# A change to a kernel

A Trainium2 kernel in raw Bass. Each change is traced through the code before it is run; then its result is given, and at the end why.

## The inputs

From the reference program:

~~~python
D_MODEL = 1024
BATCH = 1
SEQ = 256
DEPTH = 1
CONV_DIM = 512
CONV_WIDTH = 31
GLA_HEADS = 4
GLA_DK = 128
GLA_DV = 256
GLA_LOWRANK = 16
GLA_TAU = 16.0
GLA_CHUNK = 64
QK_DIM = GLA_HEADS * GLA_DK
V_DIM = GLA_HEADS * GLA_DV
N_BRANCH = 2
N_GROUPS = 4
EXPERTS_PER_GROUP = 8
N_EXPERTS = N_GROUPS * EXPERTS_PER_GROUP
TOP_K = 2
D_EXPERT = 512
EPS = 1e-6
N_MOD = 6
IN_SIZES = (2 * CONV_DIM, QK_DIM, QK_DIM, V_DIM, V_DIM, GLA_LOWRANK, N_BRANCH * D_MODEL)
IN_DIM = 2 * CONV_DIM + 2 * QK_DIM + 2 * V_DIM + GLA_LOWRANK + N_BRANCH * D_MODEL
ATTN_GROUPS = ((128, 1), (512, 4), (2048, 16))
N_ATTN_GROUPS = len(ATTN_GROUPS)
HEADS_PER_GROUP = 6
ATTN_HEADS = N_ATTN_GROUPS * HEADS_PER_GROUP
HEAD_DIM = 64
ATTN_WIDTH = ATTN_HEADS * HEAD_DIM
ATTN_OUT_WIDTH = HEADS_PER_GROUP * HEAD_DIM
REL_BUCKETS = 32
REL_MAX_DISTANCE = 2048
POOL_WINDOWS = (2, 4, 8, 16)
POOL_WIDTH = D_MODEL
POOL_GROUP = POOL_WIDTH // len(POOL_WINDOWS)
SSD_INNER = D_MODEL
SSD_HEAD_DIM = 64
def setup_inputs(seed=0):
    out = dict(first_inputs(seed))
    for name, value in second_inputs(seed + 1).items():
        if name != "x":
            out[name + "_2"] = value
    return out
def setup_inputs(seed=0):
    import zlib
    import numpy as np
    out = dict(_drawn_inputs(seed))
    spreads = {}
    factors = {'g_norm1': 3.339,
     'b_dw': 8.0,
     'g_conv_ln': 6.402,
     'b_conv_ln': 8.0,
     'b_conv_pw': 8.0,
     'b_a2': 8.0,
     'g_gla_norm': 6.684,
     'g_norm2': 2.878,
     'b_router_g': 8.0,
     'b_router_e': 8.0,
     'rel_bias_2': 7.733,
     'ln1_g_2': 3.582,
     'b_gate_2': 8.0,
     'ssd_conv_b_2': 4.74,
     'ssd_norm_w_2': 6.52,
     'ln2_g_2': 4.694,
     'ffn_conv_b_2': 4.837,
     'final_g_2': 25.873,
     'ssd_d_2': 49.206}
    for name, (base, spread) in spreads.items():
        noise = np.random.default_rng([zlib.crc32(name.encode()), seed]).standard_normal(out[name].shape)
        drawn = base * np.exp(spread * noise) if base else spread * noise
        out[name] = __import__('jax').numpy.asarray(drawn.astype(out[name].dtype))
    for name, factor in factors.items():
        out[name] = (out[name] * factor).astype(out[name].dtype)
    return out
~~~

## The kernel

This version passes the check below. Parts that the changes do not touch are left out, as marked.

~~~python
from contextlib import ExitStack
import concourse.bass as bass
from concourse import mybir
import numpy as np
F32 = mybir.dt.float32
F32R = mybir.dt.float32r
U32 = mybir.dt.uint32
ALU = mybir.AluOpType
ACT = mybir.ActivationFunctionType
AX = mybir.AxisListType.X
P = 128
S = 256
# ... lines 13 to 16 left out
SLOT = 2048
NU = 4
UNIT = 1024
WIDE = 4096
# ... lines 21 to 34 left out
    at, out = 0, {}
# ... lines 36 to 48 left out
        at, n = CONST_AT[name]
# ... lines 50 to 82 left out
        self.name, self.sem, self.at, self.count = name, None, {}, 0
    def up(self, label=None, by=1):
        self.count += by
        self.at[label] = self.count
# ... lines 87 to 105 left out
def build(nc, T, out, scratch):
    ctx = ExitStack()
    with ctx:
# ... lines 109 to 112 left out
        ARENA = 40870
        FINE = 12288
        arena = ctx.enter_context(nc.sbuf_tensor("arena", [P, ARENA], F32))
        with nc.sbuf_tensor("fine1", [P, FINE], F32R) as fine1:
            pass
        with nc.sbuf_tensor("above", [P, FINE], F32) as above:
            pass
        fine2 = ctx.enter_context(nc.sbuf_tensor("fine2", [P, FINE], F32R))
        idxb = ctx.enter_context(nc.sbuf_tensor("idxb", [P, 17], U32))
        banks = [ctx.enter_context(nc.psum_tensor(f"bank{i}", [P, 512], F32)) for i in range(8)]
        def shaped(v, *shape):
            names = "abcd"[:len(shape)]
            return v.rearrange(f"p ({' '.join(names)}) -> p {' '.join(names)}", **dict(zip(names, shape)))
        def flat(v):
            names = "abcd"[:len(v.shape) - 1]
            return v.rearrange(f"p {' '.join(names)} -> p ({' '.join(names)})")
        top = [0]
        def buf(n, *shape, at=None):
            if at is None:
                at = top[0]
                top[0] += n
            assert at + n <= ARENA, (at, n)
            v = arena[:, at:at + n]
            return shaped(v, *shape) if shape else v
        def repeat(v, n):
            return v.rearrange("p (o m) -> p o m", o=1).to_broadcast([P, n, v.shape[1]])
        def spread(v, n):
            return v.rearrange("p (m o) -> p m o", o=1).to_broadcast([P, v.shape[1], n])
        ring = [buf(SLOT) for _ in range(NS)]
        xbase = top[0]
        xT = buf(2048, 2, 1024)
        consts = buf(NCONST0)
        cols = buf(NCOLS)
        def col(name, i=0, n=1):
            at = COL_AT[name][0] + i
            return cols[:, at:at + n]
        h = buf(2048, 8, 256)
        u = buf(2048, 8, 256)
        mod = buf(64)
        am = buf(24)
        rstd = buf(256)
        rstd_of = buf(2)
        perm = buf(16, 2, 8)
        aacc_at = top[0]
        aacc = buf(1024, 2, 512)
        base = top[0]
        sq = shaped(flat(xT), 8, 256)
        consts1_at = top[0]
        consts1 = buf(NCONST1)
        cacc = buf(1024, 4, 256)
        sig = buf(1024, 4, 256)
        q_at = top[0]
        q = buf(1024, 4, 256)
        kk = buf(1024, 4, 256)
        v = buf(2048, 2, 1024)
        r = u
        gates = buf(4096, 16, 256)
        cz = buf(8 * 37, 8, 37)
        early_at = ARENA - 3 * WIDE
        assert top[0] <= early_at
        St = buf(3072, 3, 4, 256, at=early_at)
        qb = buf(1024, 4, 256, at=early_at + 3072)
        top[0] = early_at + WIDE
        scr = buf(5120)
        zp = buf(4 * 286, 4, 286)
        bcs = buf(1024, 4, 256)
        tmpm = buf(512)
        small = buf(64)
        attn = buf(1024, 2, 4, 128, at=xbase)
        kdT = buf(1024, 2, 4, 128, at=xbase + 1024)
        a1 = tmpm[:, 0:256]
        oh = shaped(flat(u)[:, 0:1152], 3, 384)
        rep = shaped(scr[:, 0:1152], 3, 384)
        lgT = shaped(scr[:, 2048:3072], 2, 512)
        lx = shaped(scr[:, 3072:4096], 2, 512)
        *es, eb, qe, ke = (scr[:, 1024 * i:1024 * i + 1024] for i in range(5))
        qf, kf, bf = flat(q), flat(kk), flat(bcs)
        dec = small[:, 0:16]
        dec3 = shaped(dec, 4, 4)
        ss = small[:, 16:24]
        rs = small[:, 24:32]
        on = shaped(scr[:, 1024:3072], 2, 1024)
        junk = tmpm[:, 256:512]
        mu = tmpm[:, 0:256]
# ... lines 197 to 203 stand in the diff
            return consts[:, at:at + n] if at < NCONST0 else consts1[:, at - NCONST0:at - NCONST0 + n]
        ident, ones, u128, before = (const(n) for n in ("ident", "ones", "u128", "before"))
        invcnt = shaped(const("invcnt"), 4, 256)
        iota = const("iota")
        down4 = const("down4")
        sel = const("sel")
        eps = col("eps")
        u64 = const("u64")
        masks = shaped(const("masks"), 7, 128).bitcast(U32)
        rtab, wa2 = col("rtab", 0, 18), col("w_a2", 0, 512)
        wr = shaped(col("w_r", 0, 288), 8, 36)
        wa1 = shaped(col("w_a1", 0, 128), 8, 16)
        wdt = shaped(col("w_dt", 0, 128), 8, 16)
        top[0] = base
        lgc = buf(256)
        rt = shaped(buf(256), 2, P)
        gm, wg, mx, oh4, t4, ex, sel8, m8, oi, o1, o2, om, ws, tmp = (rt[:, :, a:a + n] for a, n in (
            (0, 1), (1, 1), (2, 1), (4, 4), (8, 4), (12, 4), (16, 8), (24, 8), (32, 2), (40, 8), (48, 8), (56, 8), (64, 8), (72, 32)))
        comb = buf(64, 2, 32)
        mask = buf(64, 2, 32)
        rank = buf(64, 2, 32)
# ... lines 225 to 246 stand in the diff
        merged = u
        dtx = buf(32)
        dtt = buf(192)
        dx, dl, da, dcs, dd = (dtt[:, 32 * i:32 * i + 32] for i in range(5))
        an = dtt[:, 160:176]
        gate_b = [buf(2048, 8, 256) for _ in range(2)]
        zs = buf(2048, 8, 256)
        p0 = buf(8 * 264, 8, 264)
        base2 = top[0]
        q2 = buf(2304, 9, 256)
        k2 = buf(2304, 9, 256)
        vT = buf(2304, 2, 1152)
        toep = buf(18 * 256, 18, 256)
        scs = [buf(768) for _ in range(2)]
        pTs = [buf(768) for _ in range(2)]
        ya = buf(768, 2, 384)
        yaF = q2[:, 0:3, :]
        sm = buf(64)
        lsum = sm[:, 16:28]
        toep4 = toep.rearrange("p (g h) n -> p g h n", g=3)
        top[0] = base2
        over = top[0]
        top[0] = over + 768
        p1, p2 = (buf(8 * 264, 8, 264) for _ in range(2))
        pd = buf(2048, 8, 256)
        py = shaped(flat(p0)[:, 0:2048], 8, 256)
        xb = buf(12 * 259, 12, 259)
        xc = buf(3072, 12, 256)
        top[0] = over
        xT2 = buf(2048, 2, 1024)
        xd = buf(1024)
        BT = buf(256)
        S0 = buf(1024)
        ys = shaped(flat(xb)[:, 0:2048], 8, 256)
        cbm = buf(256, 2, 128)
        Lbs = [buf(512) for _ in range(2)]
        Cds = [buf(512) for _ in range(2)]
        assert top[0] <= over + 768 + 2 * 2112 + 2048
        top[0] = base2
        hidF = buf(22 * 256, 22, 256)
        NP_ = 4
        pads = [buf(2 * 258, 2, 258) for _ in range(NP_)]
        cv = [buf(512, 2, 256) for _ in range(NP_)]
        hT = buf(2048, 2, 1024)
        final_row = buf(1024)
        last_ss = buf(3)
        pieces, at_piece, loads, load_at = [], {}, [], {}
        def add_load(name, src, kt, n):
            slot = len(loads) % NS
            load_at[name] = len(loads)
            loads.append((shaped(ring[slot][:, 0:kt * n], kt, n), src))
            return loads[-1][0]
        def columns(w, c0, n):
            return w[:, c0:c0 + n].rearrange("(t p) n -> p t n", p=P)
        def add_pieces(name, w, c0, n, some=None):
            for i in some or range((n + 255) // 256):
                width = min(256, n - 256 * i)
                p = Piece(len(pieces), name, i, width)
                p.slot = add_load((name, i), columns(w, c0 + 256 * i, width), KT, width)
                at_piece[name, i] = p.n
                pieces.append(p)
        w_in, w_in2 = T["w_in"][0], T["w_in_2"][0]
        add_pieces("q", w_in, IN1["q"], 512)
        for name, n in (("k", 512), ("gt", 512), ("a", 512), ("r", 1024), ("v", 1024), ("gates", 2048)):
            add_pieces(name, w_in, IN1[name], n)
        w_pw = [add_load(("pw", i), columns(T["w_conv_pw"][0], 512 * i, 512), 4, 512) for i in range(2)]
        add_pieces("gla_o", T["w_gla_o"][0], 0, 1024)
        add_pieces("w_out", T["w_out"][0], 0, 1024)
        LOADS1, PIECES1 = len(loads), len(pieces)
        add_pieces("q2", w_in2, IN2["q"], 1152)
        add_pieces("k2", w_in2, IN2["k"], 1152)
        add_pieces("v2", w_in2, IN2["v"], 1024)
        w_v8 = add_load("v8", columns(w_in2, IN2["v"] + 1024, 128), KT, 128)
        add_pieces("pool", w_in2, IN2["pool"], 1024)
        add_pieces("z", w_in2, IN2["z"], 1024)
        add_pieces("gate0", w_in2, IN2["gates"], 1024)
        add_pieces("xbc", w_in2, IN2["xbc"], 1536)
        add_pieces("gate1", w_in2, IN2["gates"] + 1024, 1024, (0,))
        w_a = [add_load(("w_a", i), columns(T["w_a_2"][0], 512 * i, 512), 3, 512) for i in range(2)]
        w_pool = add_load("pool_w", T["pool_w_2"][0].rearrange("g (t p) n -> p (g t) n", p=P), 8, 256)
        add_pieces("gate1", w_in2, IN2["gates"] + 1024, 1024, (1, 2, 3))
        add_pieces("gate2", w_in2, IN2["gates"] + 2048, 1024)
        add_pieces("w_b", T["w_b_2"][0], 0, 1024)
        add_pieces("w_c", T["w_c_2"][0], 0, 1024)
        add_pieces("w_o", T["w_o_2"][0], 0, 1024)
        add_pieces("up", T["ffn_w_up_2"][0], 0, 5632)
        NPIECES = len(pieces)
        down = T["ffn_w_down_2"][0]
        w_down = [add_load(("down", i), down[256 * i:256 * i + 256, :].rearrange("(t p) n -> p t n", p=P), 2, 1024)
                  for i in range(11)]
        fines = (fine1, fine2)
        x_hi = [shaped(f[:, 0:2048], 8, 256) for f in fines]
        x_lo = [shaped(f[:, 2048:4096], 8, 256) for f in fines]
        w_parts = [[[f[:, 4096 + UNIT * (2 * i + j):4096 + UNIT * (2 * i + j) + UNIT] for j in range(2)] for i in range(NU)]
                   for f in fines]
        FACTOR = dict(q="u1", k="u1", gt="u1", a="u1", r="u1", v="u1", gates="u1", gla_o="og", w_out="merged1",
                      q2="u2", k2="u2", v2="u2", pool="u2", z="u2", gate0="u2", xbc="u2", gate1="u2", gate2="u2",
                      w_b="py", w_c="ys", w_o="merged2", up="u3")
        FIRST = dict(u1="q", og="gla_o", merged1="w_out", u2="q2", py="w_b", ys="w_c", merged2="w_o", u3="up")
        BEFORE = dict(og=("gates", 7), merged1=("gla_o", 3), py=("gate2", 3), ys=("w_b", 3), merged2=("w_c", 3), u3=("w_o", 3))
# ... lines 347 to 358 stand in the diff
            n = 12 * quad + i
            return n % NW, wides[n % NW].rearrange("p (e t n) -> p e t n", e=2, t=4 if i < 8 else 2), n
        def general_of(e0, i):
            n = 96 + 3 * e0 + i
            kt, cs = ((8, 512), (8, 512), (4, 1024))[i]
            at = GENERAL[n % NG]
            return at, shaped(wides[at], kt, cs), n
        x_in, consts_in, cols_in, consts1_in, oh_in = (signal(n) for n in ("x_in", "consts_in", "cols_in", "consts1_in", "oh_in"))
        consts_late, cols_late = signal("consts_late"), signal("cols_late")
        row_out, rep_out, toep_in, final_in = (signal(n) for n in ("bias_row_out", "bias_rows_out", "toep_in", "final_row_in"))
        out_written = [signal(f"out_written{i}") for i in range(4)]
        ada_in = [signal(f"ada_in{i}") for i in range(9)]
        ring_in = [signal(f"ring_in{i}") for i in range(NS)]
        wide_in = [signal(f"wide_in{i}") for i in range(NW)]
        general_in = [signal(f"general_in{i}") for i in range(NW)]
        h_in, ada_row_v, normed, scaled_v, x_lo_v, w_lo_v, out_v = (signal(n) for n in (
            "h_in", "ada_rows_by_vector", "normed", "scaled_by_vector", "x_lo", "w_lo_by_vector", "pieces_out_by_vector"))
        mod_out, logit, cum, decay_v, masked, states_out, conv, lnorm_v, o_norm, og_out = (signal(n) for n in (
            "mod_out", "decay_logits", "cumulated", "decay_by_vector", "masked", "states_out", "conv_taps",
            "layer_norm_by_vector", "o_normed", "o_gated"))
        route, gathered, hid_v, expert_v, general_v, moe_h = (signal(n) for n in (
            "routed", "gathered", "hidden_by_vector", "experts_by_vector", "general_by_vector", "moe_added"))
        dtx_v, biased, soft_v, pT_out, ya_v, dt_v, yaF_out, pooled, conv2_v, ssd_v, ssd_l, ssd_y, ssd_n, ffn_v, down_v, last_v = (
            signal(n) for n in (
                "dt_in", "scores_biased", "maxima", "weights_turned_out", "attention_out", "dt_by_vector", "attention_turned_out",
                "pooled", "conv2_by_vector", "ssd_in_by_vector", "ssd_decay_by_vector", "ssd_out", "ssd_normed", "ffn_conv",
                "down_x_lo_by_vector", "ends_by_vector"))
        cact_on, ada_row_a, sq_a, rstd_a, scaled_a, x_hi_a, w_hi_a, out_a = (signal(n) for n in (
            "cact", "ada_rows_by_scalar", "squared_by_scalar", "rms", "scaled_by_scalar", "x_hi", "w_hi", "pieces_out_by_scalar"))
        rep_on, softplus, decay_a, kd_out, lnorm_a, o_sq, o_norm_a, act_on = (signal(n) for n in (
            "bias_rows", "softplus", "decay_by_scalar", "kd_turned_out", "layer_norm_by_scalar", "o_squared", "o_normed_by_scalar", "activated"))
        uT_out, route_a, silu_a, send_out, hidT_out, expert_a, general_a = (signal(n) for n in (
            "u_turned_out", "routed_by_scalar", "silu_of_experts", "send_turned_out", "hidden_turned_out", "experts_by_scalar",
            "general_by_scalar"))
        gate_sig, exps, dt_a, py_out, xc_on, ssd_a, ssd_e, ssd_q, ffn_a, down_hi, last_a = (signal(n) for n in (
            "gates_on", "weights", "dt_by_scalar", "py_out", "xc_on", "ssd_in_by_scalar", "ssd_decay_by_scalar", "ssd_squared",
            "ffn_silu", "down_x_hi", "ends_by_scalar"))
        fills = signal("fills")
        x_turned, norm_sum, ada_sum, ada_mod, rep_made, products_of, small_made, scores, kd_turned, states, ln_sum, o_made, on_turned, conv_out = (
            signal(n) for n in ("x_turned", "norm_sum", "ada_sum", "ada_mod", "bias_rows_made", "products", "decay_in", "scores", "kd_turned",
                                "states", "layer_norm_sum", "o_made", "o_turned", "conv_out"))
        router, u_turned, gather, up_made, send_turned, hid_turned, down_made, sent, general_t = (signal(n) for n in (
            "router", "u_turned", "gather", "expert_up", "send_turned", "hidden_turned", "expert_down", "sent", "general_products"))
        late, scores2, p_turned, weighed, ya_turned, branch_out, ssd_t, ssd_y_made, down_done, h_turned = (signal(n) for n in (
            "late_columns", "scores2", "weights_turned", "weighed", "attention_turned", "branch_out", "ssd_products", "ssd_y_made",
            "down_products", "h_turned"))
        branch_v = signal("gated_branch")
        squares, perm_out, perm_in = signal("squares_added"), signal("gain_out"), signal("gain_in")
        held = {}
        def bank_of(done, label):
            return banks[held.get((done.name, label), 0)]
        def lo_done(n, half):
            return w_lo_v[n, half]
        def out_of(name):
            return out_v if name in ON_VECTOR else out_a
        def ada_slot(f):
            if f < 8:
                return f, ada_slots[f], None
            if f < 20:
                return (f - 8) % 3, ada_slots[(f - 8) % 3], f - 3 if f >= 11 else f - 8
            if f < 24:
                return (8, 2)[f % 2], ada_slots[(8, 2)[f % 2]], {20: None, 21: 19}.get(f, f - 2)
            return (f - 24) % 3, ada_slots2[(f - 24) % 3], f - 3 if f >= 27 else None
        ADA = (range(0, 4), range(4, 10), range(10, 16))
        def ada_group(j):
            return [g for g in range(3) if j in ADA[g]][0]
        def ada_row(g):
            return ada_row_v if g < 2 else ada_row_a
        def ada_source(f):
            w, c0 = (T["w_ada"][0], 512 * (f // 2)) if f < 24 else (T["w_ada_f"], 512 * (f // 2 - 12))
            return w[512 * (f % 2):512 * (f % 2) + 512, c0:c0 + 512].rearrange("(t p) n -> p t n", p=P)
        LEVEL_PIECES = (3, 3, 2, 2, 2, 2, 2)
        LEVEL_TAPS = (4, 5, 5, 5, 5, 4, 3)
        STATES_AT = 5
        SSD_PIECES = (1, 1, 1, 1, 1, 0, 0, 0)
        heads = [(ic, hh) for ic in range(2) for hh in range(6)]
        ssd_jobs = [(tc, g, hq) for tc in range(2) for g in range(2) for hq in range(2)]
        rows = 18 * 384
        def tensor_program(e):
# ... lines 438 to 450 left out
            def make_first(p, half, bank):
# ... lines 452 to 462 left out
                if half:
                    for kt in range(KT):
                        e.wait_ge(*x_lo_v[name, "tile", kt])
# ... lines 466 to 468 left out
            def make(half_at):
# ... lines 470 to 481 left out
                if first:
                    e.wait_ge(*x_lo_v[FACTOR[p.name], half])
# ... lines 484 to 496 left out
            def advance(name, n):
                for _ in range(n):
                    assert pieces[state["split"] // 2].name == name, (pieces[state["split"] // 2].name, name)
# ... lines 500 to 529 left out
            def norm(i, squares=sq):
# ... lines 531 to 535 left out
                ins.then_inc(*norm_sum.up(i))
# ... lines 537 to 658 left out
            e.wait_ge(*conv["taps"])
# ... lines 660 to 669 left out
            for tc in range(2):
                for g in range(2):
                    bank = misc(og_out, (tc, g))
# ... lines 673 to 678 left out
            e.wait_ge(*act_on["conv"])
# ... lines 680 to 712 left out
            e.matmul(bank[:, 0:256], ones, sq[:, 6, :], start=False, stop=True).then_inc(*norm_sum.up(1))
# ... lines 714 to 737 left out
            e.matmul(bank[:, 0:64], before, flat(mask), start=True, stop=False, skip_group_check=True)
            e.matmul(bank[:, 32:64], ones, mask[:, 0, :], start=False, stop=True, skip_group_check=True).then_inc(*router.up("ranks"))
            def gather_tokens(quad, gs=(0, 1)):
                for g in gs:
                    bank = take(2 + g, gathered, (quad, g))
                    for j in range(4):
                        k = 4 * g + j
                        for tc in range(2):
                            ins = e.matmul(bank[:, j * P:j * P + P], uT[:, tc, k * P:k * P + P],
# ... lines 747 to 753 left out
            for quad in range(8):
# ... lines 755 to 793 left out
                ob = [take(2 + n, (expert_a, expert_v)[n], ("ye", quad)) for n in range(2)]
                e.wait_ge(*hidT_out[quad])
                if quad == 7:
                    for k in range(4):
                        s, _, n = wide_of(quad, 8 + k)
                        slot = shaped(wides[s], 4, 1024)
# ... lines 800 to 819 left out
                for m in range(8):
                    if quad == 0 and m % 2 == 0:
                        take(4 + m // 2, moe_h, m + 1)
                    if m == 0:
                        e.wait_ge(*expert_a["ye", quad])
                    if m == 4:
                        e.wait_ge(*expert_v["ye", quad])
                    if quad == m == 0:
                        e.wait_ge(*mod_out[2])
                    ins = e.matmul(banks[4 + m // 2][:, (m % 2) * 256:(m % 2) * 256 + 256], ye[:, i, m * P:m * P + P],
# ... lines 830 to 833 left out
            with e.If_ne(reg, 0):
# ... lines 835 to 839 left out
                for e0 in range(0, NE, 2):
                    bank = banks[1 + e0 // 2 % 3]
                    if e0 >= 6:
                        e.wait_ge(*general_v["combB", e0 - 6])
# ... lines 844 to 846 left out
                    ins.then_inc(*general_t.up(("combB", e0)))
                e.wait_ge(*general_v["combB", NE - 2])
# ... lines 849 to 1100 left out
        def vector_program(e):
# ... lines 1102 to 1127 left out
            def move_out(p):
# ... lines 1129 to 1135 left out
                elif p.name == "gla_o":
# ... lines 1137 to 1143 left out
                elif p.name == "w_out":
# ... lines 1145 to 1149 left out
                elif p.name == "k2":
# ... lines 1151 to 1153 left out
                elif p.name == "w_b":
# ... lines 1155 to 1157 left out
                elif p.name == "w_c":
# ... lines 1159 to 1161 left out
                elif p.name == "w_o":
# ... lines 1163 to 1165 left out
                elif p.name == "up":
# ... lines 1167 to 1189 left out
            def low_half():
# ... lines 1191 to 1194 left out
                tt(lo, flat(p.slot[:, 4 * half:4 * half + 4, :]), hi.bitcast(F32), ALU.subtract).then_inc(*w_lo_v.up((p.n, half)))
                state["split"] += 1
                flush(NU - 1)
            def advance(name, n):
                for _ in range(2 * n):
                    assert pieces[state["split"] // 2].name == name, (pieces[state["split"] // 2].name, name)
# ... lines 1201 to 1205 left out
            def x_low(name, src, g):
# ... lines 1207 to 1209 left out
                tt(x_lo[ph][:, at, :], src[:, at, :], x_hi[ph][:, at, :].bitcast(F32), ALU.subtract).then_inc(*x_lo_v.up((name, g)))
# ... lines 1211 to 1229 left out
            def norm_split(i, name, g_col):
                ph = int(at_piece[FIRST[name], 0] >= PIECES1)
                for k in range(KT):
# ... lines 1233 to 1235 left out
                    ins.then_inc(*x_lo_v.up((name, "tile", k)))
# ... lines 1237 to 1250 left out
            def rest(k):
                e.wait_ge(*scaled_v[0, k])
                e.wait_ge(*x_hi_a["u1", "tile", k])
                tt(x_lo[0][:, k, :], u[:, k, :], x_hi[0][:, k, :].bitcast(F32), ALU.subtract).then_inc(*x_lo_v.up(("u1", "tile", k)))
# ... lines 1255 to 1305 left out
            def factors(li):
# ... lines 1307 to 1309 left out
                late, early = (slice(m, 2 * m), slice(0, m)) if li else (slice(0, 2 * m), slice(0, 2 * m))
# ... lines 1311 to 1316 left out
                tt(ko[:, :, early], kt[:, :, early], et[:, :, early], ALU.mult).then_inc(*decay_v.up(("k", li)))
            def conv_taps():
                e.wait_ge(*out_v["a", 1])
                e.wait_ge(*fills["zp"])
                for m in range(4):
                    ts(cacc[:, m, :], zp[:, m, 0:256], col("w_dw", m * 31), ALU.mult, col("b_dw", m), ALU.add).then_inc(
                        *conv.up((m, 0)))
                yield
                for j in range(1, 31):
                    for m in range(4):
                        e.wait_ge(*conv[m, j - 1])
                        stt(cacc[:, m, :], zp[:, m, j:j + 256], col("w_dw", m * 31 + j), cacc[:, m, :], ALU.mult, ALU.add).then_inc(
                            *conv.up((m, j) if j < 30 or m < 3 else "taps"))
# ... lines 1330 to 1333 left out
            for li in range(7):
# ... lines 1335 to 1355 left out
                if li == STATES_AT:
# ... lines 1357 to 1360 left out
                    tt(flat(qb), qf, eb, ALU.mult).then_inc(*decay_v.up("qb"))
# ... lines 1362 to 1404 left out
            for tc in range(2):
                for g in range(2):
                    e.wait_ge(*on_turned[tc, g])
                    e.wait_ge(*act_on["r", g])
                    for j in range(4):
                        m = 4 * g + j
                        ins = stt(r[:, m, tc * P:tc * P + P], bank_of(og_out, (tc, g))[:, j * P:j * P + P], col("g_gla_norm", m),
                                  r[:, m, tc * P:tc * P + P], ALU.mult, ALU.mult)
                    ins.then_inc(*og_out.up((tc, g)))
            e.wait_ge(*act_on["gates", 1])
            for m0 in range(0, 8, 2):
# ... lines 1416 to 1423 left out
                elif m0 < 6:
                    x_low("og", r, m0 // 2 - 1)
            e.wait_ge(*act_on["gates", 3])
# ... lines 1427 to 1514 left out
            for quad in range(8):
# ... lines 1516 to 1539 left out
                e.tensor_copy(ye[:, i, 512:1024], banks[3][:, :]).then_inc(*expert_v.up(("ye", quad)))
            with e.If_ne(reg, 0):
# ... lines 1542 to 1549 left out
                for e0 in range(0, NE, 2):
                    e.wait_ge(*general_t["combB", e0])
                    e.tensor_copy(combB[:, e0:e0 + 2, :], shaped(banks[1 + e0 // 2 % 3][:, :], 2, 256)).then_inc(
                        *general_v.up(("combB", e0)))
                e.wait_ge(*general_v["combB", NE - 2])
                for x in range(NE):
                    hb = x % 2
                    for g in range(2):
# ... lines 1558 to 1565 left out
                        tt(hv, hv, combB[:, x:x + 1, :].to_broadcast([P, 2, 256]), ALU.mult).then_inc(*general_v.up(("hid", x, g)))
# ... lines 1567 to 1765 left out
            e.wait_ge(*act_on["z", 1])
# ... lines 1767 to 1834 left out
        def scalar_program(e):
# ... lines 1836 to 1838 left out
            def move_out(p):
# ... lines 1840 to 1843 left out
                for j, ps in enumerate(one):
# ... lines 1845 to 1847 left out
                    elif p.name == "k":
                        ins = act(kk[:, m, :], ps, ACT.Copy)
                    elif p.name == "gt":
                        ins = act(sig[:, m, :], ps, ACT.Sigmoid)
                    elif p.name == "r":
                        ins = act(r[:, m, :], ps, ACT.Copy)
                    elif p.name == "gates":
                        ins = act(gates[:, m, :], ps, ACT.Copy)
                    elif p.name == "q2":
                        ins = act(q2[:, m, :], ps, ACT.Copy, scale=0.125)
                    elif p.name == "pool":
                        ins = act(p0[:, m, 8:264], ps, ACT.Copy)
                    elif p.name == "z":
                        ins = act(zs[:, m, :], ps, ACT.Copy)
                    elif p.name in ("gate0", "gate1", "gate2"):
                        i = int(p.name[4])
                        ins = act(gate_b[i % 2][:, m, :], ps, ACT.Identity, bias=col("b_gate_2", 8 * i + m))
                    elif p.name == "xbc":
# ... lines 1866 to 1868 left out
                elif p.name == "v2":
                    ins = act(vT[:, :, c:c + 256], both, ACT.Copy)
                elif p.name == "up":
# ... lines 1872 to 1885 left out
            def high_half():
# ... lines 1887 to 1892 left out
                elif at >= 2 * PIECES1:
                    e.wait_ge(*sent[7])
                hi = w_parts[int(p.n >= PIECES1)][at % NU][0][:, 0:4 * p.width]
                act(hi, flat(p.slot[:, 4 * half:4 * half + 4, :]), ACT.Copy).then_inc(*w_hi_a.up((p.n, half)))
                state["split"] += 1
                flush(NU - 1)
            def advance(name, n):
                for _ in range(2 * n):
                    assert pieces[state["split"] // 2].name == name, (pieces[state["split"] // 2].name, name)
# ... lines 1902 to 1917 left out
            def root(i):
                e.wait_ge(*norm_sum[i])
# ... lines 1920 to 2023 left out
            ins.then_inc(*act_on.up("conv"))
            e.wait_ge(*out_a["r", 3])
            for g in range(2):
                act(r[:, 4 * g:4 * g + 4, :], r[:, 4 * g:4 * g + 4, :], ACT.Silu).then_inc(*act_on.up(("r", g)))
            flush()
            e.wait_ge(*out_a["gates", 7])
            for g in range(4):
                act(gates[:, 4 * g:4 * g + 4, :], gates[:, 4 * g:4 * g + 4, :], ACT.Sigmoid).then_inc(*act_on.up(("gates", g)))
            advance("gla_o", 1)
            for g in range(2):
                e.wait_ge(*og_out[1, g])
                x_high("og", r, g)
# ... lines 2036 to 2050 left out
            for tc in range(2):
                for g in range(2):
                    e.wait_ge(*u_turned[tc, g])
                    act(shaped(uT[:, tc, :], 8, P)[:, :, 64 * g:64 * g + 64],
# ... lines 2055 to 2062 left out
            for quad in range(8):
# ... lines 2064 to 2079 left out
                act(ye[:, i, 0:512], banks[2][:, :], ACT.Copy).then_inc(*expert_a.up(("ye", quad)))
# ... lines 2081 to 2152 left out
            for g in range(2):
                act(zs[:, 4 * g:4 * g + 4, :], zs[:, 4 * g:4 * g + 4, :], ACT.Silu).then_inc(*act_on.up(("z", g)))
# ... lines 2155 to 2197 left out
            for g in range(2):
                e.wait_ge(*ssd_n["y", g])
                x_high("ys", ys, g)
            advance("w_c", 3)
            flush()
            advance("w_o", 1)
            for g in range(2):
                e.wait_ge(*out_v["w_c", 2 * g + 1])
                x_high("merged2", merged, g)
            advance("w_o", 3)
            flush()
            advance("up", 1)
            norm_rows(4, lambda pair: out_v["w_o", pair])
            norm_split(4, "u3", lambda k: col("ln2_g_2", k))
            advance("up", 5)
            for tc in range(2):
                for g in range(2):
                    e.wait_ge(*h_turned[tc, g])
                    act(hT[:, tc, 512 * g:512 * g + 512], bank_of(last_a, ("h", tc, g))[:, :], ACT.Copy).then_inc(
                        *last_a.up(("h", tc, g)))
            advance("up", 16)
            def down_high(n):
                if n % 2 == 0:
                    e.wait_ge(*ring_in[load_at["down", n // 2] % NS]["down", n // 2])
                if n < NU:
                    e.wait_ge(*products_of[NPIECES - (NU - n + 1) // 2, n % 2])
                else:
                    e.wait_ge(*down_done[n - NU])
                act(w_parts[1][(2 * NPIECES + n) % NU][0], w_down[n // 2][:, n % 2, :], ACT.Copy).then_inc(*down_hi.up(("w", n)))
            def down_x_high(i):
                at = 2 * (i % 4)
                if i < 4:
                    e.wait_ge(*products_of[NPIECES - 1, i // 2])
                else:
                    e.wait_ge(*down_done[2 * (i - 4) + 1])
                e.wait_ge(*ffn_v["hid", 11 + i])
                act(x_hi[1][:, at:at + 2, :], hidF[:, 2 * i:2 * i + 2, :], ACT.Copy).then_inc(*down_hi.up(("x", i)))
            down_high(0)
            flush(1)
            down_high(1)
            down_x_high(0)
            flush()
            for i in range(11):
                if i:
                    down_x_high(i)
                    down_high(2 * i)
                    down_high(2 * i + 1)
            act(last_ss[:, 2:3], eps, ACT.Sqrt)
            for tc in range(2):
                e.wait_ge(*last_v["y", tc, 1])
                e.activation(xT[:, tc, :], hT[:, tc, :], ACT.Square, bias=0.0, scale=1.0,
                             accum_out=last_ss[:, tc:tc + 1]).then_inc(*last_a.up(("sq", tc)))
                e.wait_ge(*last_a["sq", tc])
                act(last_ss[:, tc:tc + 1], last_ss[:, tc:tc + 1], ACT.Sqrt, bias=eps, scale=1.0 / D).then_inc(
                    *last_a.up(("rms", tc)))
        def gpsimd_program(e):
            e.memset(cz[:, :, :], 0.0).then_inc(*fills.up("cz"))
            e.memset(a1[0:17, :], 1.0).then_inc(*fills.up("a1"))
            e.memset(zp[:, :, 0:30], 0.0).then_inc(*fills.up("zp"))
            e.wait_ge(*row_out[0])
            e.wait_ge(*scores[2, 1])
            e.dma_start(bass.AP(scratch.tensor, 0, [[rows, P], [1, rows]]),
                        bass.AP(scratch.tensor, P * rows, [[0, P], [1, rows]])).then_inc(*rep_out.up(0, 16))
            e.wait_ge(*moe_h[7])
            e.memset(p0[:, :, 0:8], 0.0).then_inc(*fills.up("p0"))
            e.wait_ge(*yaF_out[1])
            e.memset(p1[:, :, 0:8], 0.0)
            e.memset(p2[:, :, 0:8], 0.0).then_inc(*fills.up("p12"))
            e.memset(xb[:, :, 0:3], 0.0).then_inc(*fills.up("xb"))
            e.wait_ge(*out_v["w_c", 3])
            for i in range(NP_):
                e.memset(pads[i][:, :, 0:2], 0.0).then_inc(*fills.up(("ffn", i)))
        def sync_program(e):
            def ada(j):
                for f in (2 * j, 2 * j + 1):
# ... lines 2273 to 2280 stand in the diff
            def load(name, n=1):
                for i in range(n):
                    label = (name, first[name]) if name in first else name
                    at = load_at[label]
                    prior = at - NS
                    if prior >= 0 and not LOADS1 <= at < LOADS1 + NS:
                        kind = names[prior]
                        if kind in at_piece:
                            e.wait_ge(*lo_done(at_piece[kind], 1))
                        elif kind[0] == "down":
                            e.wait_ge(*down_v["w", 2 * kind[1] + 1])
                        else:
                            e.wait_ge(*fp32_done(kind))
                    elif prior >= 0:
                        e.wait_ge(*sent[7])
                    slot, src = loads[at]
                    e.dma_start(slot, src).then_inc(*ring_in[at % NS].up(label, 16))
                    if name in first:
                        first[name] += 1
            names = list(load_at)
            first = {n[0]: 0 for n in names if isinstance(n, tuple)}
            def fp32_done(kind):
                if kind == "v8":
                    return late["v8"]
                if kind == "pool_w":
                    return branch_out["pool", 3]
                if kind[0] == "pw":
                    return conv_out[4 * kind[1] + 2]
                return branch_out["w_a", 4 * kind[1] + 2]
            def expert(quad, i):
                s, slot, n = wide_of(quad, i)
                if n >= NW:
                    prior, pi = (n - NW) // 12, (n - NW) % 12
                    e.wait_ge(*(up_made[prior, pi | 1] if pi < 8 else down_made[prior, pi - 8 | 1]))
                elif n < len(early):
                    e.wait_ge(*on_turned[1, 1])
                    if n == 1:
# ... lines 2318 to 2327 stand in the diff
                    return
                src, at, kt = (w1v, 4 * (i // 2), 4) if i < 4 else (w3v, 4 * (i // 2) - 8, 4) if i < 8 else (w2v, 2 * (i // 2) - 8, 2)
                for x in range(2):
                    e.dma_start(slot[:, x, :, :], src[quad, :, 2 * (i % 2) + x, at:at + kt, :]).then_inc(*wide_in[s].up(n, 16))
            e.dma_start(xT, T["x"].rearrange("o (t p) d -> p (o t) d", p=P)).then_inc(*x_in.up(0, 16))
            e.dma_start(consts[:, 0:CONSTS_FIRST], T["consts"][:, 0:CONSTS_FIRST]).then_inc(*consts_in.up("first", 16))
            e.dma_start(cols[:, 0:COLS_FIRST], T["cols"][:, 0:COLS_FIRST]).then_inc(*cols_in.up("first", 16))
            for j in range(4):
                ada(j)
                if j == 1:
                    e.dma_start(flat(oh)[0:33, :], T["consts"][0:33, NCONST0 + NCONST1:NCONST]).then_inc(*oh_in.up(0, 16))
            load("q", 2)
            load("k", 1)
            e.dma_start(cols[:, COLS_FIRST:NCOLS], T["cols"][:, COLS_FIRST:NCOLS]).then_inc(*cols_late.up(0, 16))
            e.dma_start(consts1, T["consts"][:, NCONST0:NCONST0 + NCONST1]).then_inc(*consts1_in.up(0, 16))
            load("k", 1)
            ada(4)
            e.dma_start(consts[:, CONSTS_FIRST:NCONST0], T["consts"][:, CONSTS_FIRST:NCONST0]).then_inc(*consts_late.up(0, 16))
            load("gt", 1)
            ada(5)
            load("gt", 1)
            ada(6)
            load("a", 2)
            ada(7)
            load("r", 3)
            ada(8)
            load("r", 1)
            load("v", 2)
            ada(9)
            load("v", 2)
            load("gates", 2)
            ada(10)
            load("gates", 2)
            ada(11)
            load("gates", 4)
            ada(12)
            load("pw", 2)
            load("gla_o", 1)
            expert(0, 0)
            load("gla_o", 1)
            expert(0, 1)
            ada(13)
            load("gla_o", 1)
            expert(0, 2)
# ... lines 2372 to 2377 stand in the diff
                if quad == 4:
                    e.wait_ge(*route["flag"])
                    reg = e.alloc_register()
                    e.reg_load(reg, idxb[0:1, 16:17])
                for i in range(0 if quad else len(early), 12):
                    expert(quad, i)
            with e.If_ne(reg, 0):
                e.wait_ge(*sent[7])
                for x in range(NE):
                    for i, name in enumerate(("w1", "w3", "w2")):
                        s, slot, n = general_of(x, i)
                        if n - 96 >= NG:
                            px, pi = (n - NG - 96) // 3, (n - NG - 96) % 3
                            e.wait_ge(*(general_t["up", px, 1, pi] if pi < 2 else general_t["down", px]))
                        e.dma_start(slot, T[name][0, x].rearrange("(t p) n -> p t n", p=P)).then_inc(*general_in[s].up(n, 16))
                for s in GENERAL:
                    e.wait_ge(*general_in[s].now())
                e.wait_ge(*general_t["down", NE - 1])
                e.wait_ge(*general_a["silu", NE - 1, 1])
            load("q2", 5)
            e.wait_ge(*rep_out[0])
            e.wait_ge(*sent[7])
            e.dma_start(toep, bass.AP(scratch.tensor, 127, [[rows - 1, P], [384, 18], [1, 256]])).then_inc(*toep_in.up(0, 16))
            load("k2", 5)
            load("v2", 4)
            load("v8")
            load("pool", 4)
            load("z", 4)
            load("gate0", 4)
            load("xbc", 6)
            load("gate1", 1)
            load("w_a", 2)
            load("pool_w")
            load("gate1", 3)
            load("gate2", 4)
            load("w_b", 4)
            load("w_c", 4)
            load("w_o", 4)
            e.wait_ge(*out_v["w_c", 3])
            e.dma_start(final_row, T["final_row"]).then_inc(*final_in.up(0, 16))
            load("up", 22)
            load("down", 11)
            for tc in range(2):
                for g in range(2):
                    e.wait_ge(*last_v["out", tc, g])
                    e.dma_start(out[0, tc * P:tc * P + P, 512 * g:512 * g + 512], xT[:, tc, 512 * g:512 * g + 512]).then_inc(
                        *out_written[2 * tc + g].up(0, 16))
            for s in range(4):
                e.wait_ge(*out_written[s][0])
        for program in (tensor_program, vector_program, scalar_program, gpsimd_program, sync_program):
            program(Blank())
        for s in signals:
            s.sem, s.count = ctx.enter_context(nc.semaphore(s.name)), 0
        block = ctx.enter_context(nc.Block())
        block.sync(sync_program)
        block.gpsimd(gpsimd_program)
        block.scalar(scalar_program)
        block.vector(vector_program)
        block.tensor(tensor_program)
DIRECT = ["x", "w_ada", "w_in", "w_conv_pw", "w_gla_o", "w_out", "w1", "w3", "w2", "w_ada_f", "w_in_2", "w_a_2", "pool_w_2", "w_b_2", "w_c_2", "w_o_2",
          "ffn_w_up_2", "ffn_w_down_2"]
def lay_columns(inputs):
    def fcol(v):
        return v.reshape(-1, P).T
    def taps(v):
        return v.reshape(v.shape[0], -1, P).transpose(2, 1, 0).reshape(P, -1)
    def pad(v):
        return np.concatenate([v, np.zeros((P - v.shape[0], v.shape[1]), np.float32)])
    def tiles(v):
        return v.reshape(-1, P, v.shape[1]).transpose(1, 0, 2).reshape(P, -1)
    def rows(v):
        return np.broadcast_to(v.reshape(1, -1), (P, v.size))
    a = {k: np.asarray(v) for k, v in inputs.items()}
    parts = {
        "w_dw": taps(a["w_dw"][0]), "ssd_conv_w_2": taps(a["ssd_conv_w_2"][0]),
        "ffn_conv_w_2": taps(a["ffn_conv_w_2"][0]),
# ... lines 2454 to 2464 left out
    for name, n in COLS:
        v = parts[name] if name in parts else fcol(a[name])
        assert v.shape == (P, n), (name, v.shape)
        out.append(v)
    return np.ascontiguousarray(np.concatenate(out, 1).astype(np.float32, copy=False))
# ... lines 2470 to 2486 left out
~~~

## The check

Each version is built for the chip and then run in the instruction-level simulator with its race detector on. The run must end, and the outputs must be finite and agree with the reference within bounds. A version can fail by a data race, a semaphore race, a deadlock, NaN or inf, wrong values, a read of memory that it has not written, or a refusal by the build. The simulator fills memory that was never written with NaN and refuses most reads of bytes that still belong to an earlier tile. The race detector takes semaphore waits and drains, with what follows from them, as order. Queue order serves between TensorE's matmuls and transposes, except in the row-tile case below; on another engine it does not order a compute instruction's write after an earlier compute instruction's read, whatever the distance. It also counts as data races, when nothing orders them, two engines on one PSUM bank and 32-partition quadrant, reads included; two matmuls from different row tiles of one tiling mode into one bank and quadrant; and two Pool instructions in which different Q7 cores both read or both write the same 16 partitions, the cores being counted from each operand's start partition. A wait on an engine's compute instruction covers its earlier compute instructions. Most reads of SBUF or PSUM bytes last written under another tensor's name are refused, padding included.

## Change 1, to the kernel above

~~~diff
--- before.py
+++ after.py
@@ -197,7 +197,7 @@
         ada_slots = [flat(gates)[:, 0:SLOT], flat(gates)[:, SLOT:2 * SLOT], flat(St)[:, 0:SLOT], arena[:, q_at:q_at + SLOT],
                      flat(v), scr[:, 0:SLOT], scr[:, SLOT:2 * SLOT], arena[:, q_at - SLOT:q_at],
                      arena[:, early_at + SLOT:early_at + 2 * SLOT]]
-        ada_slots2 = [arena[:, q_at:q_at + SLOT], flat(v), arena[:, consts1_at:consts1_at + SLOT]]
+        ada_slots2 = [arena[:, xbase:xbase + SLOT], arena[:, consts1_at:consts1_at + SLOT], flat(u)]
         assert NCONST1 + 1024 >= SLOT
         def const(name):
             at, n = CONST_AT[name]
@@ -225,22 +225,24 @@
         slotn = buf(64, 2, 32)
         combO = buf(64, 2, 32)
         cnt = buf(2)
-        uT_at = top[0]
-        uT = buf(2048, 2, 1024)
+        uT_at = 2 * SLOT
+        uT = buf(2048, 2, 1024, at=uT_at)
         hot = buf(2 * 32 * CAP, 2, 32, CAP)
         hot2 = hot.rearrange("p t e c -> p t (e c)")
+        assert top[0] <= q_at
+        top[0] = q_at + WIDE
         sendw = buf(512, 2, 2, 128)
         sendT = buf(512, 2, 256)
         xg = buf(2048, 2, 8, 128)
         s1 = buf(512)
         hid = buf(512)
         hidT = buf(1024, 2, 4, 128, at=aacc_at)
-        ye = buf(2048, 2, 1024)
+        ye = buf(2048, 2, 1024, at=xbase)
         moe_end = top[0]
         assert moe_end <= early_at
         combT = buf(256, at=xbase + 1024)
-        combB = buf(8192, 32, 256, at=uT_at + 2048)
-        assert uT_at + 2048 + 8192 <= moe_end
+        combB = buf(8192, 32, 256, at=q_at)
+        assert q_at + 8192 <= moe_end
         hidG = buf(2048, 2, 4, 256, at=uT_at)
         sG = buf(1024, 2, 512, at=xbase)
         top[0] = base
@@ -347,12 +349,10 @@
         ROWS = ("v", "v2")
         TILE_BY_TILE = ("u1", "u2", "u3")
         ON_VECTOR = ("a", "gla_o", "w_out", "k2", "w_b", "w_c", "w_o")
-        early = [arena[:, at:at + WIDE] for at in (early_at + WIDE, early_at + 2 * WIDE, early_at)]
-        wides = early + [arena[:, 0:WIDE]] + [above[:, WIDE * i:WIDE * i + WIDE] for i in range(FINE // WIDE)] + [
-            arena[:, WIDE:2 * WIDE]]
-        assert 2 * WIDE == xbase + 2048
+        early = [arena[:, at:at + WIDE] for at in (early_at + WIDE, early_at + 2 * WIDE, early_at, q_at)]
+        wides = early + [arena[:, 0:WIDE]] + [above[:, WIDE * i:WIDE * i + WIDE] for i in range(FINE // WIDE)]
         NW = len(wides)
-        GENERAL = list(range(NW - 1))
+        GENERAL = [i for i in range(NW) if i != 3]
         NG = len(GENERAL)
         w1v, w3v, w2v = (T[n][0].rearrange("(j e) (p t) n -> j p e t n", e=4, p=P) for n in ("w1", "w3", "w2"))
         def wide_of(quad, i):
@@ -2273,8 +2273,10 @@
                     s, mem, prior = ada_slot(f)
                     if prior is not None:
                         e.wait_ge(*ada_sum[prior])
+                    elif f == 25:
+                        e.wait_ge(*act_on["conv"])
                     elif f == 26:
-                        e.wait_ge(*act_on["conv"])
+                        e.wait_ge(*og_out[1, 1])
                     elif f >= 24:
                         e.wait_ge(*o_made[1, 1])
                     e.dma_start(shaped(mem, 4, 512), ada_source(f)).then_inc(*ada_in[s].up(f, 16))
@@ -2318,10 +2320,8 @@
                         e.wait_ge(*lnorm_v["scaled"])
                 elif n == len(early):
                     e.wait_ge(*w_lo_v[PIECES1 - 1, 1])
-                elif n < NW - 1:
+                else:
                     e.wait_ge(*products_of[PIECES1 - 1, 1])
-                else:
-                    e.wait_ge(*norm_sum[1])
                 if quad == 7 and i >= 8:
                     for x in range(4):
                         e.dma_start(shaped(wides[s], 4, 1024)[:, x, :], w2v[quad, :, x, i - 8, :]).then_inc(*wide_in[s].up(n, 16))
@@ -2372,6 +2372,7 @@
             load("gla_o", 1)
             ada(14)
             load("w_out", 2)
+            expert(0, 3)
             ada(15)
             load("w_out", 2)
             for quad in range(8):
~~~

### Trace

1. The hunks, in order.
   - `ada_slots2` becomes `arena[xbase:+2048]`, `arena[consts1_at:+2048]`, `flat(u)`. The old slots were q/kk, v, consts1.
   - `uT` moves to arena 4096 (ring slot 2). `hot` follows `cnt`. The MoE work buffers start at `q_at + WIDE`, `ye` goes to `xbase`, `combB` to `q_at`, and `hidG` follows `uT_at`.
   - `early` gains a fourth slot at `q_at`, the last wide `arena[4096:8192]` goes, and `GENERAL` leaves out index 3.
   - In `ada`, f=25 now waits `act_on["conv"]` and f=26 waits `og_out[1, 1]`.
   - `expert` loses its `norm_sum[1]` branch.
   - `expert(0, 3)` is issued before `ada(15)`.

2. Layout numbers. The removed assert `2 * WIDE == xbase + 2048` gives xbase = 6144, so NS = 3 and the ring covers 0 to 6144. `uT` is 4096..6144 (ring slot 2) and `ye` is 6144..8192 (xT). The wide slot `arena[:, 0:WIDE]` takes ring slots 0 and 1 only, so it does not meet `uT`.

3. Do the new asserts hold? The bufs from `base` are lgc 256, rt 256, five of 64, and cnt 2, giving 834. `hot` is 64*CAP. With four experts in the 128 columns of `sendw`, CAP is 32 and `hot` is 2048, so top is base + 2882. `q_at` is base + NCONST1 + 2048, and `NCONST1 + 1024 >= SLOT` gives NCONST1 at least 1024, so 2882 <= 3072. After `top[0] = q_at + WIDE` come 512 + 512 + 2048 + 512 + 512 = 4096, so `moe_end` is exactly `q_at + 8192`. `q_at + 8192 <= moe_end` holds with equality. The gates buffer ended at the same place, so `moe_end <= early_at` also holds.

4. Wide slots. The list has 4 + 1 + 3 = 8 members, as before (3 + 1 + 3 + 1). With NW = 8, index 3 is `q_at` and index 4 is `arena[0:4096]`. `GENERAL` without 3 has seven members, and `combB` (q_at to q_at+8192) overlaps wide 3, which the general path does not use. That is consistent. `n == len(early)` is now n = 4, which waits `w_lo_v[PIECES1 - 1, 1]`, the last reader of the ring slots. n = 5..7 are the `above` slots and wait for the last products.

5. Does `expert(0, 3)` overwrite live q, kk or v? Its branch waits `on_turned[1, 1]`, and earlier on the sync queue f=24 waited `o_made[1, 1]`. Attention reads of q, kk and v precede those on TensorE. The old ada slots at `q_at` and v no longer exist, so no ada data lies there. `for i in range(0 if quad else len(early), 12)` starts at 4, so expert 3 is loaded once.

6. f=24 into xbase. Those bytes hold `attn` and `kdT`. The wait `o_made[1, 1]` covers their TensorE readers. f=27 and f=30 reuse the slot behind `ada_sum[24]` and `ada_sum[27]`. The same bytes are `sq` for norm 1, so does `ada_sum[30]` precede the squares? The TensorE order of ada 15 against `w_out` lies in lines left out, so this remains unsettled.

7. f=25 into consts1. The bytes reach into `cacc`. The old f=26 used this slot after `o_made[1, 1]` and `act_on["conv"]`. The new f=25 comes after f=24 on the sync queue, so the same two waits have passed. The set of waits for those bytes is unchanged.

8. f=26 into `flat(u)`. `r = u`, so the DMA writes the bytes of `r`. The last writes of `r` are VectorE's `stt(r[:, m, ...], bank_of(og_out, ...)...)` with `ins.then_inc(*og_out.up((tc, g)))`. `og_out[1, 1]` therefore covers the writes of the gated output. Who reads `r` after that?
   - ScalarE, in the printed lines: `e.wait_ge(*og_out[1, g])` followed by `x_high("og", r, g)`.
   - VectorE, after the og loop: `e.wait_ge(*act_on["gates", 1])`, then in the `m0` loop `x_low("og", r, m0 // 2 - 1)`, so groups 0 and 1 at m0 = 2 and 4.

   These reads make the left factor of `gla_o`. They start only once `og_out` has been raised, which is exactly the event that releases the DMA.

9. Does another wait on the sync queue place f=26 after those reads? The order is `load("pw", 2)`, gla_o 0, expert 0, gla_o 1, expert 1, then `ada(13)`.
   - gla_o 0 has ring prior gates 7, so it waits for that piece's low half.
   - gla_o 1 has prior pw 0, so it waits `conv_out[4 * 0 + 2]`, which is `conv_out[2]`.
   - expert 0 waits `on_turned[1, 1]`, and expert 1 also waits `lnorm_v["scaled"]`.
   - gla_o 2, with prior pw 1, comes after `ada(13)` and cannot help.

   `x_hi_a` and `x_lo_v` for "og" appear in none of these. `conv_out[2]` is a TensorE product of the convolution branch, which does not use `r`.

10. Could `conv_out[2]` imply the reads through a bank release? The vector loop at m0 = 2 handles the second pair of columns and calls `x_low("og", r, 0)` in that trip, and group 1 at m0 = 4. A release that depends on trip 4 cannot be needed for the product at index 2. The two `take` lines are not printed, but a release from trip 4 before product 2 would itself be circular if trip 2 needs that product. On ScalarE, the `x_high` calls also sit behind the four gate sigmoids and `advance("gla_o", 1)`. The DMA has no wait on them.

11. Consequence. The 2048 columns of `w_ada_f` may land while `x_high` or `x_low` reads `r`. The DMA queue and the compute engines are ordered only by semaphores. The Trainium skill's architecture page ("The Big Picture") says that engines run in parallel and synchronise only through semaphores. The race detector needs an order from the read to the later write, and there is none.

12. Could a deadlock be found first? f=26 now waits `og_out[1, 1]`, which needs `on_turned[1, 1]` and `act_on["r", g]`. The sync queue had already passed `on_turned[1, 1]` at expert 0, and the silu of `r` needs only pieces loaded earlier. No cycle shows. NaN is unlikely, since every slot is filled by DMA.

13. Weighing. The asserts hold and the wide slots are consistent. The slot at `u` guards the write of `r` but not its two later readers. The missing order exists on every schedule, and the detector should report it before any final comparison of values. The xbase slot against `sq` is a second, unproved suspicion of the same kind. The forecast is a data race between the DMA of f=26 and the reads of `r` by `x_high` or `x_low`.

Verdict before the run: it fails with a data race (chance of passing: 10 in 100).

### Result

The version failed with a data race.

~~~text
RaceCondition: Single-core race (core 0)
WRITE(arena) without proper synchronization with prior op READ(arena) which is DVE instruction #302, but this WRITE is only synchronized with DVE instructions through #295. The current op is SDMA packets on HWDGE queue of SP (qSPDynamicHW) engines 0,1,2,3,4,5,6,7,8,9,10,11,12,13,14,15 (#65 on engine 0).
Prior Instruction I-2975 : DVE TensorTensor wait:S[x_hi]>=9 out=[dt.float32r@fine1_set+2048:[[12288, 128], [1, 1024]]] in=[dt.float32@arena_set+13514:[[40870, 128], [1, 1024]], dt.float32@fine1_set:[[12288, 128], [1, 1024]]] op=AluOpType.subtract  update:S[x_lo]++1
Current Instruction I-163 :  SP DMACopy wait:S[o_gated]>=4 out=[dt.float32@arena_set+13514:[[40870, 128], [512, 4], [1, 512]]] in=[dt.float32@in_w_ada_f_set+512:[[2048, 128], [262144, 4], [1, 512]]] queue=qSPDynamicHW mode=Copy oob_is_err=True cce_op=AluOpType.bypass single_packet=False ant_dge_precooked=True  update:S[ada_in2]+=16
~~~

## Trying a fix

Step 8 found it. The DMA is f=26, released by `o_gated` >= 4, which is `og_out[1, 1]`. The prior read is the `x_low("og", r, 0)` subtract, DVE #302, past #295. A repair needs order after both groups' reads; `x_lo_v["og", 1]` gives it, because `x_low` likely waits for `x_high`.

~~~diff
--- before.py
+++ after.py
@@ -2277,5 +2277,5 @@
                         e.wait_ge(*act_on["conv"])
                     elif f == 26:
-                        e.wait_ge(*og_out[1, 1])
+                        e.wait_ge(*x_lo_v["og", 1])
                     elif f >= 24:
                         e.wait_ge(*o_made[1, 1])
~~~

The signal is raised by the last VectorE read of `r`, and the `x_hi` wait in front of that read should bring the ScalarE reads under it. The wait adds a deadlock risk: `ada(13)` now holds the queue until trip m0 = 4, though both `pw` loads and the first two `gla_o` loads precede it. Left-out later uses of `u` and `sq` against the new slots could show a second race. Passing is somewhat likelier than not. Chance of passing: 62 in 100.

The patched version passed the check.

The run confirms that the new wait orders the DMA after the reads the detector checked; the patched version was not run on a chip. This cures the fault. It gives up the early issue of f=26: f=27, `gla_o` 2 and `expert(0, 2)`, which stand behind it on the sync queue, are held with it. The added wait made no deadlock. That `x_low` of group 1 waits for `x_high` rested on a left-out line.

## Why change 1 failed

The Trainium skill's big-picture page says that the engines synchronise only through semaphores; against another engine's compute, a DMA is held back only by the waits on the queue that issues it. So a buffer's new writer must be ordered after its last readers, here by a wait. Before the change no slot of `ada_slots2` lay on `u`, so no late ada load could meet these reads. A chip is exposed as well: `w_ada_f` data landing early would corrupt the `gla_o` factor (not run).

The trace in hindsight. The forecast was right, and by the right cause: steps 8 and 9 decided it.

False:
- Step 5, "The old ada slots at `q_at` and v no longer exist": that holds for `ada_slots2` alone. `ada_slots` still has `arena[:, q_at:q_at + SLOT]` and `flat(v)`, for f=3 and f=4, before q and v are written.
- Step 7, "The set of waits for those bytes is unchanged": the old f=26 also followed `on_turned[1, 1]` and `lnorm_v["scaled"]` from experts 0 and 1; the new f=25 precedes them.
- Step 8, "exactly the event that releases the DMA": `x_high` of group 0 needs only `og_out[1, 0]`.
- Step 11, "The 2048 columns of `w_ada_f`": the DMA fills 2048 columns of the arena, with 512 rows by 512 columns of `w_ada_f`.

CAP in step 3, `cacc` in step 7 and the bank releases in step 10 rested on unprinted lines or guesses. The second suspicion, xbase against `sq`, is also in the patched version, whose pass settles it for the simulator only.

To carry over. When a load is moved onto a buffer that other code uses, under the same name or an alias, list every reader of those bytes after their last write. Check that the load's waits, with what follows from them, place it after the last reader on each engine, not only after the write that the readers themselves await.
